# A change to a kernel

A Trainium2 kernel in raw Bass. Each change is traced through the code before it is run; then its result is given, and at the end why.

## The inputs

From the reference program:

~~~python
D_MODEL = 1024
BATCH = 1
SEQ = 256
DEPTH = 2
GRID_W = 64
CTX_LEN = 256
N_MOD = 9
D_FF = 2816
RMS_EPS = 1e-6
NEG_INF = -1e30
ROPE_THETA = 10000.0
N_MIX_GROUPS = 4
GROUP_W = D_MODEL // N_MIX_GROUPS
MIX_W = N_MIX_GROUPS * GROUP_W
MLA_HEADS = 4
MLA_NOPE = 64
MLA_ROPE = 32
MLA_V = GROUP_W // MLA_HEADS
MLA_Q_LORA = 256
MLA_KV_LORA = 128
MLA_QBLK = 128
NAT_HEADS = 4
NAT_HD = GROUP_W // NAT_HEADS
NAT_KR = 8
NAT_KC = 16
GDN_HEADS = 4
GDN_DK = 64
GDN_DV = GROUP_W // GDN_HEADS
GDN_CHUNK = 64
SSM_HEADS = 4
SSM_P = GROUP_W // SSM_HEADS
SSM_GROUPS = 2
SSM_STATE = 128
SSM_CHUNK = 128
CONV_K = 5
MLA_COLS = MLA_Q_LORA + MLA_KV_LORA + MLA_ROPE
NAT_COLS = 3 * GROUP_W
GDN_QK = GDN_HEADS * GDN_DK
GDN_QKV = 2 * GDN_QK + GDN_HEADS * GDN_DV
GDN_COLS = GDN_QKV + GROUP_W + 4 * GDN_HEADS
SSM_XBC = GROUP_W + 2 * SSM_GROUPS * SSM_STATE
SSM_COLS = GROUP_W + SSM_XBC + 2 * SSM_HEADS
IN_COLS = MLA_COLS + NAT_COLS + GDN_COLS + SSM_COLS
~~~

The reference program's inputs, by name, type and shape:

~~~text
x: float32 [1, 256, 1024]
c: float32 [1, 1024]
ctx: float32 [1, 256, 1024]
c_ctx: float32 [1024]
w_mod: float32 [2, 1024, 9216]
b_mod: float32 [2, 9216]
norm_g: float32 [2, 6, 1024]
ffn1_w1: float32 [2, 1024, 2816]
ffn1_w3: float32 [2, 1024, 2816]
ffn1_w2: float32 [2, 2816, 1024]
ffn2_w1: float32 [2, 1024, 2816]
ffn2_w3: float32 [2, 1024, 2816]
ffn2_w2: float32 [2, 2816, 1024]
w_in: float32 [2, 1024, 3256]
w_out: float32 [2, 1024, 1024]
mla_gq: float32 [2, 256]
mla_gkv: float32 [2, 128]
mla_wuq: float32 [2, 256, 384]
mla_wukv: float32 [2, 128, 512]
mla_gout: float32 [2, 256]
nat_rpb: float32 [2, 4, 15, 31]
nat_gout: float32 [2, 256]
gdn_conv_w: float32 [2, 5, 768]
gdn_a_log: float32 [2, 2, 4]
gdn_dt_bias: float32 [2, 2, 4]
gdn_gnorm: float32 [2, 64]
ssm_conv_w: float32 [2, 5, 768]
ssm_conv_b: float32 [2, 768]
ssm_a_log: float32 [2, 2, 4]
ssm_dt_bias: float32 [2, 2, 4]
ssm_d: float32 [2, 4]
ssm_gnorm: float32 [2, 256]
~~~

## The kernel

This version passes the check below. Parts that the changes do not touch are left out, as marked.

~~~python
from contextlib import ExitStack
import numpy as np
import concourse.bass as bass
from concourse import mybir
F32 = mybir.dt.float32
F32R = mybir.dt.float32r
ALU = mybir.AluOpType
ACT = mybir.ActivationFunctionType
AX = mybir.AxisListType.X
P = 128
RING = 4
SLOT = 8 * 272
# ... lines 13 to 23 left out
def constants(grid_w, window, theta, rope, lat):
# ... lines 25 to 44 left out
    pos = np.arange(lat)
# ... lines 46 to 57 left out
    for d in range(2):
        for level, s in enumerate(LEVELS):
            size = 1 << s
# ... lines 61 to 66 left out
def trunk(nc, out, consts, x, c, ctx, c_ctx, w_mod, b_mod, norm_g, ffn1_w1, ffn1_w3, ffn1_w2,
# ... lines 68 to 70 left out
    LAYERS, D, _ = w_in.shape
    KC = D // P
    FF = ffn1_w1.shape[2]
    FB = FF // P
    LAT, CTX = x.shape[1], ctx.shape[1]
    T = LAT + CTX
    HALF = CTX
# ... lines 78 to 81 left out
    NT = T // P
    MLA_SCALE, NAT_SCALE, GDN_SCALE = 96 ** -0.5, 64 ** -0.5, 64 ** -0.5
    PARTS = 2
    HB = FB // PARTS
    MOD_PIECES = NMOD * D // 256
    PAIRS = FB // 2
    IN_PIECES = [[(1184, 256)], [(1440, 256)], [(1696, 256)], [(1952, 272)], [(2224, 256), (3248, 8)],
                 [(2480, 256)], [(2736, 256)], [(2992, 256)], [(0, 256)], [(256, 160)], [(416, 256)],
# ... lines 90 to 108 stand in the diff
        stages += [((name, l, 0), count, True) for name, count in ffn_pieces(l, 0)]
        stages += [(("in", l), len(IN_PIECES), True), (("mix", l), MOD_PLAN["mix", l], False),
                   (("out", l), OUT_PIECES, True)]
        stages += [((name, l, 1), count, True) for name, count in (ffn_pieces(l, 1) if l < LAYERS - 1 else LAST_PIECES)]
    PIECES, SPLIT, SPLIT_PIECE = {}, [], []
    def next_piece(name, is_split):
        PIECES.setdefault(name, []).append(len(SPLIT))
        SPLIT.append(len(SPLIT_PIECE) if is_split else None)
        if is_split:
            SPLIT_PIECE.append(len(SPLIT) - 1)
# ... lines 119 to 126 stand in the diff
    MOD_FIRST, MOD_PIECE = {}, []
    for place, count in MOD_PLAN.items():
# ... lines 129 to 139 stand in the diff
    for place, count in MOD_PLAN.items():
        if place[0] == "mix":
            in_attention, in_levels, in_scan, after_scan = MIX_PIECES[place[1]]
            parts = [in_attention, in_levels] + [1] * (in_scan + after_scan)
        else:
            parts = [4, count - 4] if place == ("ffn0", 0) else [count]
        for part in parts:
# ... lines 147 to 149 left out
    assert sum(count for _, count in MOD_GROUPS) == LAYERS * MOD_PIECES
    def group_of(g):
        return next((i, first, count) for i, (first, count) in enumerate(MOD_GROUPS) if first <= g < first + count)
    def ends_group(g):
        _, first, count = group_of(g)
        return g == first + count - 1
    es = ExitStack()
    with es:
# ... lines 158 to 162 left out
        uT = sb("uT", [P, KC, T])
# ... lines 164 to 168 left out
        ring = sb("ring", [P, RING, SLOT])
# ... lines 170 to 184 left out
        ps = [es.enter_context(nc.psum_tensor(f"bank{b}", [P, 512], F32)) for b in range(8)]
        sems = {}
        def sem(name):
            if name not in sems:
                sems[name] = es.enter_context(nc.semaphore(name))
            return sems[name]
# ... lines 191 to 195 left out
        def view(at, *shape, parts=slice(0, P)):
            n = int(np.prod(shape))
            v = arena[parts, at:at + n]
            if len(shape) == 1:
                return v
            names = "abcd"[:len(shape)]
            return v.rearrange(f"p ({' '.join(names)}) -> p {' '.join(names)}",
                               **{k: s for k, s in zip(names, shape)})
        def rounded(name, at, *shape):
            return nc.alloc_sbuf_tensor_at(name, [P, *shape], F32R, offset=arena_at + 4 * at)
        uh, ul = rounded("uh", 0, KC, T), rounded("ul", 4096, KC, T)
        wh, wl = rounded("wh", 8192, 2, 2048), rounded("wl", 12288, 2, 2048)
        hh, hl = rounded("hh", 16384, HB, T), rounded("hl", 22016, HB, T)
        uTh, ul_in = rounded("uTh", ARENA, KC, T), rounded("ul_in", 15488, KC, T)
        wh_in, wl_in = rounded("wh_in", 19584, 2, SLOT), rounded("wl_in", 23936, 2, SLOT)
        hh_last, hl_last = rounded("hh_last", 16384, FB, LAT), rounded("hl_last", 22016, FB, LAT)
# ... lines 212 to 217 stand in the diff
        convT = view(0, 12, T)
        zgG = view(6144, NT, 272)
# ... lines 220 to 285 left out
        spare = [view(at, 2048) for at in (20480, 22528, 24576, 10240, 14336)]
# ... lines 287 to 296 left out
        weights_landed = [sem(f"weights_landed{s}") for s in range(RING)]
# ... lines 298 to 312 left out
        pieces_done, mods_done = sem("pieces_done"), sem("mods_done")
        wh_ready, wl_ready = sem("wh_ready"), sem("wl_ready")
        uh_ready, ul_ready = sem("uh_ready"), sem("ul_ready")
# ... lines 316 to 322 stand in the diff
        rows_out, rows_moved, meaned = sem("rows_out"), sem("rows_moved"), sem("meaned")
        hh_ready, hl_ready = sem("hh_ready"), sem("hl_ready")
        row_copied, row_turned, mod_copied = sem("row_copied"), sem("row_turned"), sem("mod_copied")
# ... lines 326 to 330 left out
        w1_done, silu_done, gated = sem("w1_done"), sem("silu_done"), sem("gated")
# ... lines 332 to 355 left out
        def unit_done(last, n):
            last.then_inc(pieces_done if n in IN_LAST_UNIT else proj_ready, 1)
# ... lines 358 to 367 left out
        GATE_CREDIT = 2
# ... lines 369 to 382 left out
            return (l, j + 1) if j < 2 else (l + 1, 0)
        def tiles_of(hs):
# ... lines 385 to 391 stand in the diff
        def pre_order(p):
            return order_of(p - 1) if p else (0, 1, 2, 3)
# ... lines 394 to 397 left out
            return ps[4 + pos if i == 0 else pos + (6 if len(order_of(q)) == 2 else 0)]
# ... lines 399 to 405 stand in the diff
            return sum(kept_over(i) + 2 * len(order_of(i)) - (2 if i % 3 == 1 else 1) for i in range(q))
# ... lines 407 to 417 stand in the diff
        def wait_ended(eng, q, b):
            count = len(order_of(q))
            if q % 3 == 1 and b == 2 * count - 2:
                eng.wait_ge(pieces_done, SPLIT[last_down(q)] - 1)
            elif b == 2 * count - 1:
                eng.wait_ge(pieces_done, SPLIT[last_down(q)] + 1)
            elif q % 3 == 1:
                eng.wait_ge(y_ended, ended_before(q) + b // 2 + 1 + (count - 1) * (b % 2))
            else:
                eng.wait_ge(y_ended, ended_before(q) + kept_over(q) + b + 1)
        def half_blocks(p):
            if p == 0:
                return [(h, m) for m in range(KC) for h in range(2)]
            order = pre_order(p)
# ... lines 432 to 452 left out
        def u_slot(p, n):
            i = n % U_SLOTS
# ... lines 455 to 462 stand in the diff
            h, m = half_blocks(p)[n]
# ... lines 464 to 471 stand in the diff
            return sum(half_stats(i) for i in range(q))
        def stat_junk(q):
            return view(24672 if q % 3 == 1 else 0, 2, 512)
# ... lines 475 to 481 stand in the diff
            place = (f"gap{j}", l)
            if place not in MOD_PLAN:
                return [None] * GAP_MODS
            assert MOD_PLAN[place] == GAP_MODS
# ... lines 486 to 508 left out
        def lane_steps(l, p):
# ... lines 510 to 517 stand in the diff
            return len(mix_mods(l)[3]) == 0
# ... lines 519 to 528 left out
        def _(sp):
            def piece(n, srcs):
                if n >= RING:
                    before = SPLIT[n - RING]
                    if before is None:
                        sp.wait_ge(mods_done, MOD_PIECE.index(n - RING) + 1)
                    else:
                        sp.wait_ge(wl_ready, before + 1)
                for dst, src in srcs:
                    sp.dma_start(dst, src).then_inc(weights_landed[n % RING], 16)
            def cols(n, k, w):
                return ring[:, n % RING, 0:k * w].rearrange("p (k w) -> p k w", k=k)
            def mod_piece(g):
                l, p = column_of(g)
                n = MOD_PIECE[g]
                src = rows(w_mod[l])[:, :, p * 256:(p + 1) * 256]
                piece(n, [(cols(n, KC, 256)[:, h:h + 4, :], src[:, h:h + 4, :]) for h in (0, 4)])
# ... lines 546 to 580 left out
            def ffn(l, f, w1, w3, w2):
                for part in range(PARTS):
                    up = up_srcs(rows(w1[l]), rows(w3[l]), part)
                    for j, n in enumerate(PIECES[f"up{part}", l, f]):
                        piece(n, up(j, n))
                        if j == 0:
# ... lines 587 to 594 stand in the diff
                            rows_write(3 * l + 2 * f)
# ... lines 596 to 602 stand in the diff
            sp.dma_start(cst[:, C_DIR:C_END], consts[:, C_DIR:C_END]).then_inc(head_in, 16)
            sp.dma_start(crow[0:8, :], c_ctx.rearrange("(k p) -> k p", p=P)).then_inc(head_in, 16)
            sp.dma_start(crow[8:16, :], c[0].rearrange("(k p) -> k p", p=P)).then_inc(head_in, 16)
            for t in range(NT):
                src = (ctx if t < 2 else x)[0, (t % 2) * P:(t % 2 + 1) * P, :]
                sp.dma_start(x_rows[:, t, :, :].rearrange("p i n -> p (i n)"), src).then_inc(sem("x_in"), 16)
# ... lines 609 to 640 left out
            def ffn_last(l, w1, w3, w2):
                for part in range(PARTS):
                    up = up_srcs(rows(w1[l]), rows(w3[l]), part)
# ... lines 644 to 698 left out
        def _(pe):
# ... lines 700 to 717 left out
            def mod_turn(g, bank):
                i, _, count = group_of(g)
                pe.wait_ge(row_copied, i + 1)
                columns = bank[:, 256:256 + 4 * count].rearrange("p (j b v) -> p j b v", b=2, v=2)
                for b in range(2):
                    turned = pe.matmul(columns[:, :, b, :], mod_row[:, b * P:(b + 1) * P],
                                       cst[:, C_SEL:C_SEL + 2 * count], start=True, stop=True)
                turned.then_inc(row_turned, 1)
            def mod_product(g, bank):
                _, first, count = group_of(g)
# ... lines 728 to 735 left out
                if g == first and first:
                    pe.wait_ge(mod_copied, first)
                for k in range(KC):
                    at = slice(32 * (k % 4), 32 * (k % 4) + 32)
                    own = 30 + 32 * k - 2 * (g - first)
                    product = pe.matmul(bank[at, 256:512], scT[:, own:own + 32], weights[:, k * 256:(k + 1) * 256],
                                        start=g == first and k < 4, stop=g == first + count - 1 and k >= 4)
                product.then_inc(mods_done, 1)
            def mod_group(g, bank):
                _, first, count = group_of(g)
# ... lines 746 to 748 left out
            def turn(p, pos):
                q, order = p - 1, pre_order(p)
                half, t = pos // 2, order[pos]
                pe.wait_ge(x_scaled, NT + tiles_before(q) + pos + 1)
                if len(order) == NT:
                    pe.wait_ge(y_sq, 2 * tiles_before(q) + 4 * half + 4)
                    pe.wait_ge(y_read, 2 * tiles_before(q) + 4 * half + 4)
                for m in range(KC):
                    at = (m % 2) * HALF + (t % 2) * P
                    last = pe.transpose(turn_bank(p, half, m)[:, at:at + P],
# ... lines 759 to 765 stand in the diff
                    mod_group(gap_mods(l, j)[0], ps[GAP_BANK])
            def split_product(bank, w_parts, x_parts, first, last):
                (w_hi, w_lo), (x_hi, x_lo) = w_parts, x_parts
# ... lines 769 to 771 left out
            def first_piece():
                def blocks(first, last):
                    for k in range(first, last):
                        for n in (2 * k, 2 * k + 1):
                            wait_low(pe, 0, n)
                        for g in range(2):
                            ws = slice((g * KC + k) * P, (g * KC + k + 1) * P)
                            done = split_product(ps[g][:, :], (wh[:, 0, ws], wl[:, 0, ws]), (uh[:, k, :], ul[:, k, :]),
                                                 k == 0, k == KC - 1)
                            if k == KC - 1:
                                done.then_inc((w1_done, pieces_done)[g], 1)
# ... lines 783 to 786 left out
            def up_piece(p, n, j, t0, fresh):
                b = SPLIT[n] % 2
                blocks_of = half_blocks(p)
                if fresh:
                    order = [(g, k, h, KC * i + k) for i, h in enumerate([blocks_of[i][0] for i in range(0, len(blocks_of), KC)])
                             for k in range(KC) for g in range(2)]
                else:
# ... lines 794 to 799 stand in the diff
                    last = split_product(ps[2 * (j % 2) + g][:, ts], (wh[:, b, ws], wl[:, b, ws]),
                                         (uh[:, k, ts], ul[:, k, ts]), k == 0, k == KC - 1)
                    if k == KC - 1 and (not fresh or at >= len(order) - 2):
                        last.then_inc((w1_done, pieces_done)[g], 1)
            def ffn(l, f):
                i, q = 2 * l + f, 3 * l + 2 * f
                order = order_of(q)
                for part in range(PARTS):
                    g0 = FB * i + HB * part
                    for j, n in enumerate(PIECES[f"up{part}", l, f]):
                        pe.wait_ge(wl_ready, SPLIT[n] + 1)
                        pe.wait_ge(gated, g0 + j - 1 + GATE_CREDIT)
                        if part and j < 2:
                            pe.wait_ge(part_moved, moved_before(q) + 2 * j + 2)
# ... lines 814 to 818 left out
                            gap_group(*((l, 1) if f else (l - 1, 2)))
# ... lines 820 to 833 stand in the diff
                        moved = b < kept_over(q)
                        return split_product(ps[b][:, :], (hh[:, k, ts], hl[:, k, ts]),
                                             (wh[:, buf, ws], wl[:, buf, ws]), k == 0 and (part == 0 or moved),
                                             k == HB - 1 and (part == 1 or moved))
# ... lines 838 to 867 stand in the diff
                    kind, j, c0, w, dest = UNITS[n]
                    t0, t1 = first_of(l, dest), T
                    if half is not None:
                        t0, t1 = half * HALF, (half + 1) * HALF
                    if gates_only(l, dest):
# ... lines 873 to 879 stand in the diff
                    ts = slice(kind * P, (kind + 1) * P)
                    return split_product(bank[:, 0:w], (uTh[:, k, ts], ul_in[:, k, ts]), w_parts,
                                         k == 0, k == KC - 1)
                pe.wait_ge(wl_ready, SPLIT[PIECES["in", l][0]] + 1)
                ways = [pre_order(p)[0] // 2, pre_order(p)[2] // 2]
# ... lines 885 to 890 stand in the diff
                            if k == KC - 1 and h == used[-1]:
# ... lines 892 to 894 left out
                for n in range(2, NU):
                    j = UNITS[n][1]
                    if j != UNITS[n - 1][1]:
                        pe.wait_ge(wl_ready, SPLIT[PIECES["in", l][j]] + 1)
# ... lines 899 to 1071 left out
                def turn(u):
                    _, t, _ = units[u]
                    pe.wait_ge(sem("att_exp"), u0 + u + 1)
                    if u >= 2:
                        pe.wait_ge(sem("att_turned_copied"), u0 + u - 1)
                    for b in range(keys(t)):
                        last = pe.transpose(ps[4 + u % 2][:, b * P:(b + 1) * P],
                                            prob(l, u)[:, b * P:(b + 1) * P], ident)
                    last.then_inc(sem("att_turned"), 1)
# ... lines 1081 to 1363 left out
                def product(n, j, b, t, i):
                    k, buf = 2 * j + b, SPLIT[n] % 2
                    if t == 0 and i == 0:
                        pe.wait_ge(hl_ready, g0 + k + 1 + GATE_CREDIT)
                    ts, ws = slice(t * P, (t + 1) * P), slice(b * D + i * 512, b * D + i * 512 + 512)
                    return split_product(ps[LAST_BANK + 2 * t + i][:, :], (hh_last[:, k, ts], hl_last[:, k, ts]),
                                         (wh[:, buf, ws], wl[:, buf, ws]), k == 0, k == FB - 1)
# ... lines 1371 to 1411 left out
        def _(act):
# ... lines 1413 to 1427 left out
            def mod_row_out(g, bank):
                i, first, count = group_of(g)
                act.wait_ge(mods_done, first + count)
                if i:
                    act.wait_ge(row_turned, i)
                A(mod_row[:, :], bank[:, 256:512], ACT.Copy).then_inc(row_copied, 1)
            def mod_column_out(g, bank):
                i, first, count = group_of(g)
                act.wait_ge(row_turned, i + 1)
                turned = bank[:, 256:256 + 4 * count]
                if first < KC:
                    m = column_of(first)[1]
                    dst = modT[:, 0, 0:2 * KC, :].rearrange("p (s m) v -> p s m v", s=2)[:, :, 2 * m:2 * m + 2, :]
                    src = turned.rearrange("p (j b v) -> p j b v", b=2, v=2)
                else:
                    dst = modT[:, :, :, :].rearrange("p l m v -> p (l m) v")[:, 2 * first:2 * (first + count), :]
                    src = turned.rearrange("p (m v) -> p m v", v=2)
                A(dst, src, ACT.Copy).then_inc(mod_copied, count)
# ... lines 1446 to 1448 left out
            def round_piece(n, floats, high=wh):
                act.wait_ge(weights_landed[n % RING], 32 * (n // RING + 1))
                if SPLIT[n] >= 2:
                    act.wait_ge(pieces_done, SPLIT[n] - 1)
                A(high[:, SPLIT[n] % 2, 0:floats], ring[:, n % RING, 0:floats], ACT.Copy).then_inc(wh_ready, 1)
            def y_stat(q, pos):
# ... lines 1455 to 1462 left out
                for b in (2 * pos, 2 * pos + 1):
# ... lines 1464 to 1468 left out
                    A(junk[:, b % 2, :], y, ACT.Square, accum_out=column(Y_ACC, b)).then_inc(y_sq, 1)
# ... lines 1470 to 1474 left out
            def x_stat(p, pos):
                order, junk = pre_order(p), stat_junk(p - 1 if p else 0)
                t, std_at = order[pos], column(X_STD, pos)
                base = 2 * tiles_before(p - 1) if p else 0
                if p == 0 or pos < len(order) - 1:
                    if p:
                        act.wait_ge(x_updated, base + 2 * pos + 2)
                    link(A(junk, x_rows[:, t, :, :], ACT.Square, accum_out=column(X_ACC, 2 * pos)))
                    A(std_at, column(X_ACC, 2 * pos), ACT.Sqrt, bias=epsc[:, 0:1], scale=1.0 / D).then_inc(x_rooted, 1)
                    return
                for i in range(2):
                    act.wait_ge(x_updated, base + 2 * pos + i + 1)
                    last = A(junk[:, i, :], x_rows[:, t, i, :], ACT.Square, accum_out=column(X_ACC, 2 * pos + i))
                    if i == 0:
                        last.then_inc(x_halved, 1)
                link(last)
                act.wait_ge(meaned, means_before(p))
                A(std_at, column(X_ACC, 2 * pos + 1), ACT.Sqrt, bias=column(X_MEAN, pos), scale=1.0 / D
                  ).then_inc(x_rooted, 1)
            def load_sqrt():
# ... lines 1495 to 1501 stand in the diff
                blocks_of = half_blocks(p)
                def made(n):
# ... lines 1504 to 1507 left out
                    act.wait_ge(x_turned, tiles_before(p - 1) + 2 * (n // KC) + 2)
                    if n >= U_SLOTS:
                        wait_low(act, p, n - U_SLOTS)
                    A(u_slot(p, n), turned_at(p, n), ACT.Identity, scale=gpre[:, j, m, h:h + 1],
                      bias=modT[:, l, 3 * j * KC + m, h:h + 1]).then_inc(u_acted, 1)
                for n, (h, m) in enumerate(blocks_of):
                    if p == 0 and n == 4:
                        mod_group(4, ps[7])
                    if p == 0 and n == 12:
# ... lines 1517 to 1542 stand in the diff
                if gap_mods(l, j)[0] is not None:
                    mod_group(gap_mods(l, j)[0], ps[GAP_BANK])
            def ffn(l, f):
                t0 = 0
# ... lines 1547 to 1553 stand in the diff
                            round_piece(up[j + 1], 2048)
                        else:
                            round_piece(down[0], sizes[0] * D)
                        act.wait_ge(w1_done, g0 + j + 1)
                        act.wait_ge(hl_ready, g0 + j - 1 + GATE_CREDIT)
# ... lines 1559 to 1577 stand in the diff
                            act.wait_ge(y_ended, ended_before(q) + b + 1)
                            A(uT[:, b, :], ps[b][:, :], ACT.Copy).then_inc(part_moved, 1)
                    else:
                        round_next(l, 2 * f)
            def proj(l):
# ... lines 1583 to 1594 left out
                for n, (kind, j, c0, w, (to, b)) in enumerate(UNITS):
# ... lines 1596 to 1599 left out
                    scale = 1.0
# ... lines 1601 to 1607 left out
                    elif to in ("cT", "nqkT"):
                        t0 = first_of(l, (to, b))
                        dst, src = {"cT": cT, "nqkT": nqkT}[to][:, b, t0:T], bank[:, t0:T]
                        scale = NAT_SCALE if to == "nqkT" and b < 2 else 1.0
# ... lines 1612 to 1908 left out
        def _(dve):
# ... lines 1910 to 1970 left out
            def blocks_of_norm(p, first=0, last=None):
                l, j = divmod(p, 3)
                high, low = high_low(p)
                blocks_of = half_blocks(p)
                def made(n):
# ... lines 1976 to 1982 left out
                    else:
                        dve.wait_ge(x_turned, tiles_before(p - 1) + 2 * (n // KC) + 2)
                    if n >= U_SLOTS:
                        wait_low(dve, p, n - U_SLOTS)
                    TS(u_slot(p, n), turned_at(p, n), gpre[:, j, m, h:h + 1], modT[:, l, 3 * j * KC + m, h:h + 1],
                       ALU.mult, ALU.add).then_inc(u_made, 1)
                def lowered(n):
# ... lines 1990 to 1994 left out
                    TT(low[:, m, at], u_slot(p, n), high[:, m, at].bitcast(F32), ALU.subtract).then_inc(low_ready, 1)
                return made, lowered
            def first_made(p):
                made, _ = blocks_of_norm(p)
                for n in range(DVE_AHEAD):
                    made(n)
            def prenorm_blocks(p, ahead):
# ... lines 2002 to 2005 left out
                for n in range(count):
                    if n + DVE_AHEAD < count:
                        made(n + DVE_AHEAD)
                    lowered(n)
# ... lines 2010 to 2018 stand in the diff
            def mean(kind, acc, pos):
                TS(column(kind, pos), column(acc, 2 * pos), 1.0 / D, EPS, ALU.mult, ALU.add).then_inc(meaned, 1)
            def gap(q):
                p, order, base, kept = q + 1, order_of(q), 2 * tiles_before(q), kept_over(q)
                def read(b):
                    pos, i = divmod(b, 2)
                    if b < kept:
                        wait_ended(dve, q, b)
                        TT(uT[:, b, :], uT[:, b, :], ps[b][:, :], ALU.add).then_inc(y_read, 1)
# ... lines 2028 to 2036 left out
                def update(pos):
                    dve.wait_ge(y_rooted, tiles_before(q) + pos + 1)
                    link(V.reciprocal(column(Y_INV, pos), column(Y_STD, pos)))
                    for b in (2 * pos, 2 * pos + 1):
                        if b < kept:
                            dve.wait_ge(row_gained, moved_before(q) + b + 1)
                        else:
                            dve.wait_ge(y_read, base + b + 1)
                        x = x_rows[:, order[pos], b % 2, :]
                        STT(x, gained_at(q, b), column(Y_INV, pos), x, ALU.mult, ALU.add).then_inc(x_updated, 1)
                def last_mean():
                    dve.wait_ge(x_halved, p)
                    mean(X_MEAN, X_ACC, len(order) - 1)
                dve.wait_ge(rows_moved, 64 * (q + 1))
                for b in range(3):
# ... lines 2052 to 2069 stand in the diff
            def ffn(l, f):
                t0 = 0
# ... lines 2072 to 2078 stand in the diff
                            split_rest(up[j + 1], 2048)
                        else:
                            split_rest(down[0], sizes[0] * D)
                        dve.wait_ge(pieces_done, SPLIT[up[j]] + 1)
                        dve.wait_ge(silu_done, g0 + j + 1)
                        ht = silu_t[:, j % 2, t0:T]
                        TT(ht, ht, ps[2 * (j % 2) + 1][:, t0:T], ALU.mult).then_inc(gated, 1)
                        dve.wait_ge(hh_ready, g0 + j + 1)
                        TT(hl[:, j, t0:T], ht, hh[:, j, t0:T].bitcast(F32), ALU.subtract).then_inc(hl_ready, 1)
# ... lines 2088 to 2286 left out
                def scale(p):
                    mx, t, h = units[2 * p]
                    dve.wait_ge(sem("att_spread"), u0 // 2 + p + 1)
                    link(V.tensor_copy(att_scale, ps[6][:, P:2 * P]))
                    TT(att_o[:, 2 * mx + h // 2, t * P:(t + 1) * P], ps[6][:, 0:P], att_scale, ALU.mult
                       ).then_inc(sem("att_out"), 1)
# ... lines 2293 to 2576 left out
        def _(pool):
# ... lines 2578 to 2582 left out
            def heads(a):
# ... lines 2584 to 2597 stand in the diff
                for b in range(kept_over(q)):
                    pos, i = divmod(b, 2)
                    pool.wait_ge(y_read, 2 * tiles_before(q) + b + 1)
                    G.tensor_tensor(gained_at(q, b), uT[:, b, :], gate_rows[2 * (order_of(q)[pos] // 2) + i], ALU.mult
                                    ).then_inc(row_gained, 1)
            def lows(p):
                high, low = high_low(p)
# ... lines 2605 to 2705 left out
            G.memset(scT[:, :], 0.0).then_inc(sem("const_set"), 1)
# ... lines 2707 to 2716 stand in the diff
                G.memset(cin[:, :, :, 258:260], 0.0).then_inc(pads_zero, 1)
# ... lines 2718 to 2749 left out
                place_inverse(l, 2)
# ... lines 2751 to 2757 stand in the diff
        'mla_gout', 'nat_rpb', 'nat_gout', 'gdn_conv_w', 'gdn_a_log', 'gdn_dt_bias', 'gdn_gnorm',
# ... lines 2759 to 2776 left out
~~~

## The check

Each version is built for the chip and then run in the instruction-level simulator with its race detector on. The run must end, and the outputs must be finite and agree with the reference within bounds. A version can fail by a data race, a semaphore race, a deadlock, NaN or inf, wrong values, a read of memory that it has not written, or a refusal by the build. The simulator fills memory that was never written with NaN and refuses most reads of bytes that still belong to an earlier tile.

## Change 1, to the kernel above

~~~diff
--- before.py
+++ after.py
@@ -90,19 +90,17 @@
                  [(672, 256)], [(928, 256)]]
     IN_WIDTH = [sum(w for _, w in ranges) for ranges in IN_PIECES]
     OUT_PIECES = D // 256
-    DOWN_BLOCKS = {True: (2, 2, 2, 2, 1, 1, 1), False: (2, 2, 2, 2, 1, 2)}
-    def down_blocks(l, f, part):
-        return DOWN_BLOCKS[(l, f, part) == (LAYERS - 1, 0, 0)]
+    DOWN_BLOCKS = (2, 2, 1, 2, 2, 2)
     def ffn_pieces(l, f):
         return [(f"{way}{part}", count) for part in range(PARTS)
-                for way, count in (("up", HB), ("down", len(down_blocks(l, f, part))))]
+                for way, count in (("up", HB), ("down", len(DOWN_BLOCKS)))]
     LAST_PIECES = [("up0", HB), ("up1", HB), ("down", PAIRS)]
-    MOD_PLAN = {("start", 0): 2, ("start1", 0): 1, ("spare", 0): 5, ("ffn0", 0): 8, ("ffn1", 0): 4, ("gap0", 0): 3, ("mix", 0): 27, ("gap1", 0): 3,
+    MOD_PLAN = {("start", 0): 2, ("start1", 0): 1, ("spare", 0): 5, ("ffn0", 0): 12, ("gap0", 0): 3, ("mix", 0): 27, ("gap1", 0): 3,
                 ("gap2", 0): 3, ("gap0", 1): 3, ("mix", 1): 10, ("gap1", 1): 3}
     assert sum(MOD_PLAN.values()) == LAYERS * MOD_PIECES
     stages = [(("start", 0), MOD_PLAN["start", 0], False)]
-    MOD_SLOTS = {"ffn0": (1, 2, 3, 4, 6, 7, 8, 9), "ffn1": (1, 2, 3, 4)}
-    MOD_AFTER = {("up0", 0, 0): ("ffn0", 0), ("up1", 0, 0): ("ffn1", 0)}
+    MOD_SLOTS = (1, 2, 3, 4, 6, 6, 7, 7, 8, 8, 9, 9)
+    MOD_AFTER = {("up0", 0, 0): ("ffn0", 0)}
     GAP_BEFORE = {("up0", 0, 0): ("start1", 0), ("in", 0): ("gap0", 0), ("up0", 0, 1): ("gap1", 0), ("up0", 1, 0): ("gap2", 0),
                   ("in", 1): ("gap0", 1), ("up0", 1, 1): ("gap1", 1)}
     for l in range(LAYERS):
@@ -119,8 +117,9 @@
     for name, count, is_split in stages:
         for j in range(count):
             next_piece(name, is_split)
-            if name in MOD_AFTER and j in MOD_SLOTS[MOD_AFTER[name][0]]:
-                next_piece(MOD_AFTER[name], False)
+            if name in MOD_AFTER:
+                for _ in range(MOD_SLOTS.count(j)):
+                    next_piece(MOD_AFTER[name], False)
             if name in GAP_BEFORE and j == 0:
                 for _ in range(MOD_PLAN[GAP_BEFORE[name]]):
                     next_piece(GAP_BEFORE[name], False)
@@ -129,11 +128,11 @@
         MOD_FIRST[place] = len(MOD_PIECE)
         MOD_PIECE += PIECES.get(place, [None] * count)
     FIRST_PIECES = [PIECES[name][0] for name in PIECES if name[0] in ("up0", "in")]
-    def ffn_mod(l, f, part, j):
+    def ffn_mods(l, f, part, j):
         place = MOD_AFTER.get((f"up{part}", l, f))
-        if place is None or j not in MOD_SLOTS[place[0]]:
-            return None
-        return MOD_FIRST[place] + MOD_SLOTS[place[0]].index(j)
+        if place is None:
+            return []
+        return [MOD_FIRST[place] + i for i, at in enumerate(MOD_SLOTS) if at == j]
     FFN_MOD_BANK = 4
     MIX_PIECES = ((15, 8, 4, 0), (2, 4, 4, 0))
     MOD_GROUPS, at = [], 0
@@ -212,6 +211,7 @@
         x_rows = xT[:, :, :].rearrange("p (t i) n -> p t i n", i=2)
         y_last = uT[:, 4:8, :].rearrange("p (t i) n -> p t i n", t=2)
         x_hat = view(16384, KC, T)
+        wh_first, wl_first = rounded("wh_first", 2048, 1, 2048), rounded("wl_first", 6144, 1, 2048)
         gate_rows = (mlaw[:, 0:512], mlaw[:, 512:1024],
                      gates[:, :, :, :].rearrange("p a t n -> p (a t n)")[:, 0:512], view(28672, 512))
         silu_t = view(27648, 2, T)
@@ -316,7 +316,6 @@
         ul_pool, post_ready = sem("ul_pool"), sem("post_ready")
         y_ended, part_moved, y_read, y_sq = sem("y_ended"), sem("part_moved"), sem("y_read"), sem("y_sq")
         row_gained, y_rooted, x_rooted = sem("row_gained"), sem("y_rooted"), sem("x_rooted")
-        x_inverted = sem("x_inverted")
         x_updated, x_halved, x_scaled, x_turned = sem("x_updated"), sem("x_halved"), sem("x_scaled"), sem("x_turned")
         u_made, u_acted, high_ready = sem("u_made"), sem("u_acted"), sem("high_ready")
         low_ready, low_pool = sem("low_ready"), sem("low_pool")
@@ -385,7 +384,7 @@
             return [2 * h + i for h in hs for i in range(2)]
         POST_BANK = 5
         NORMS = 3 * LAYERS
-        U_SLOTS, U_AHEAD, DVE_AHEAD = 6, 2, 4
+        U_SLOTS, U_AHEAD, DVE_AHEAD = 5, 2, 3
         ACT_BLOCKS, POOL_BLOCKS = (4, 5, 6, 7), (1, 3)
         def order_of(q):
             return {3 * LAYERS - 2: (2, 3), 3 * LAYERS - 3: (2, 3, 0, 1)}.get(q, (0, 1, 2, 3))
@@ -399,7 +398,7 @@
         def turn_bank(p, half, m):
             return ps[((0, 1, 4, 5), (2, 3, 6, 7))[half][m // 2] if p == 2 else 4 * half + m // 2]
         def kept_over(q):
-            return 0 if q % 3 == 1 else 5 if q == 0 else 4
+            return 0 if q % 3 == 1 else 4
         def tiles_before(q):
             return sum(len(order_of(i)) for i in range(q))
         def ended_before(q):
@@ -407,11 +406,13 @@
         def moved_before(q):
             return sum(kept_over(i) for i in range(q))
         def gained_at(q, b):
-            return view(4096, KC, T)[:, b, :] if q % 3 == 0 or (q % 3 == 2 and b < 4) else uT[:, b, :]
+            return view(4096, 4, T)[:, b, :] if q % 3 != 1 and b < 4 else uT[:, b, :]
         def scaled_at(q, pos):
-            if q % 3 == 0 or (q % 3 == 2 and pos < 2):
-                return view(4096, KC, T)[:, 2 * pos:2 * pos + 2, :]
+            if q % 3 != 1 and pos < 2:
+                return view(4096, 4, T)[:, 2 * pos:2 * pos + 2, :]
             return uT[:, 2 * pos:2 * pos + 2, :]
+        def by_tile(q):
+            return q % 3 == 0
         def last_down(q):
             l, j = divmod(q, 3)
             return PIECES["out", l][-1] if j == 1 else PIECES["down1", l, j // 2][-1]
@@ -455,8 +456,8 @@
             if p == 0:
                 return view(26624, U_SLOTS, HALF)[:, i, :]
             if p % 3 == 1:
-                return view(1024, U_SLOTS, HALF)[:, i, :]
-            return silu_t[:, i // 2, (i % 2) * HALF:(i % 2 + 1) * HALF] if i < 4 else view(29184, 2, HALF)[:, i - 4, :]
+                return view(29184, 4, HALF)[:, i, :] if i < 4 else view(28288, HALF)
+            return silu_t[:, i // 2, (i % 2) * HALF:(i % 2 + 1) * HALF] if i < 4 else view(29184, HALF)
         def high_low(p):
             return (uTh, ul_in) if p % 3 == 1 else (uh, ul)
         def turned_at(p, n):
@@ -464,8 +465,6 @@
             if p == 0:
                 return x_hat[:, m, h * HALF:(h + 1) * HALF]
             return turn_bank(p, n // KC, m)[:, (m % 2) * HALF:(m % 2 + 1) * HALF]
-        def scaled_before(p):
-            return sum(len(pre_order(i)) - 1 for i in range(1, p))
         def half_stats(q):
             return 1 + sum(2 * pos + 2 > kept_over(q) for pos in range(len(order_of(q))))
         def means_before(q):
@@ -475,7 +474,7 @@
         Y_ACC, X_ACC, Y_MEAN, X_MEAN, Y_STD, X_STD, Y_INV, X_INV = 0, 8, 16, 20, 24, 28, 32, 36
         def column(kind, i):
             return stat[:, kind + i:kind + i + 1]
-        LAST_BANK = 4
+        LAST_BANK, LAST_TURN_AT = 4, 2
         LAST_ORDER = [(t, i) for t in range(2) for i in range(2)]
         GAP_BANK, GAP_MODS = 6, 3
         def gap_mods(l, j):
@@ -510,8 +509,6 @@
             each = LANE_STEPS[l]
             return range(each * (p - 2), min(each * (p - 1), 31)) if 2 <= p < lane_pairs(l) else ()
         def mods_before(l, f, part):
-            if part == 0 and (l, f) == (0, 0):
-                return MOD_FIRST["ffn1", 0]
             after_place = {(0, 0): ("gap0", 0), (0, 1): ("gap2", 0), (1, 0): ("gap0", 1)}
             return MOD_FIRST[after_place[l, f]]
         def early_out(l):
@@ -587,8 +584,8 @@
                             mod_pieces(GAP_BEFORE.get((f"up{part}", l, f)))
                         if (l, f, part, j) == (0, 0, 0, 0):
                             spare_mods()
-                        if ffn_mod(l, f, part, j) is not None:
-                            mod_piece(ffn_mod(l, f, part, j))
+                        for g in ffn_mods(l, f, part, j):
+                            mod_piece(g)
                         if (l, f, part) == (0, 0, 0) and 2 <= j < 8:
                             params(j - 2)
                         if part == 1 and j == 2:
@@ -596,7 +593,7 @@
                         if part == 1 and j == 4:
                             rows_read(3 * l + 2 * f)
                     k = part * HB
-                    for n, count in zip(PIECES[f"down{part}", l, f], down_blocks(l, f, part)):
+                    for n, count in zip(PIECES[f"down{part}", l, f], DOWN_BLOCKS):
                         piece(n, down_srcs(rows(w2[l]), range(k, k + count), n))
                         k += count
             sp.dma_start(cst[:, 0:C_TRI], consts[:, 0:C_TRI]).then_inc(head_in, 16)
@@ -759,7 +756,8 @@
                                         scaled_at(q, pos)[:, m // 4, (m % 4) * P:(m % 4 + 1) * P], ident)
                 last.then_inc(x_turned, 1)
             def prenorm(p):
-                for pos in range(len(pre_order(p))):
+                order = pre_order(p)
+                for pos in range(1 if by_tile(p - 1) else 0, 3 if len(order) == NT else 2):
                     turn(p, pos)
             def gap_group(l, j):
                 if gap_mods(l, j)[0] is not None:
@@ -794,6 +792,8 @@
                     order = [(g, k, None, None) for g in range(2) for k in range(KC)]
                 for at, (g, k, h, low) in enumerate(order):
                     if fresh and g == 0:
+                        if low == LAST_TURN_AT and len(pre_order(p)) == NT:
+                            turn(p, NT - 1)
                         wait_low(pe, p, low)
                     ts = slice(h * HALF, (h + 1) * HALF) if fresh else slice(t0, T)
                     ws = slice((g * KC + k) * P, (g * KC + k + 1) * P)
@@ -820,14 +820,11 @@
                         if (l, f, part, j) == (0, 0, 0, SETUP_AFTER):
                             pe.wait_ge(params_in, 16 * PARAM_DMAS)
                             setup_params(1, ps[POST_BANK])
-                        g = ffn_mod(l, f, part, j)
-                        if g is not None:
-                            if part:
-                                pe.wait_ge(part_moved, moved_before(q) + kept_over(q))
+                        for g in ffn_mods(l, f, part, j):
                             mod_product(g, ps[FFN_MOD_BANK])
-                        before = ffn_mod(l, f, part, j - 1)
-                        if before is not None and ends_group(before):
-                            mod_turn(before, ps[FFN_MOD_BANK])
+                        for g in ffn_mods(l, f, part, j - 1):
+                            if ends_group(g):
+                                mod_turn(g, ps[FFN_MOD_BANK])
                     def product(n, k, at, b):
                         buf, t = SPLIT[n] % 2, order[b // 2]
                         ts, ws = slice(t * P, (t + 1) * P), slice(at * D + (b % 2) * 512, at * D + (b % 2) * 512 + 512)
@@ -838,30 +835,44 @@
                     k = 0
                     if part == 0 and (l, f) == (0, 0):
                         pe.wait_ge(sem("params_act"), 2)
-                    for n, count in zip(PIECES[f"down{part}", l, f], down_blocks(l, f, part)):
+                    def block_of(n, k, at):
+                        pe.wait_ge(hl_ready, g0 + k + 1 + GATE_CREDIT)
+                        for b in (5, 7, 6, 2, 3, 4, 0, 1):
+                            if k == 0 and b == (6 if (l, f) != (0, 0) else 4):
+                                pe.wait_ge(mod_copied, mods_before(l, f, part))
+                            if k == 0 and b == 2:
+                                pe.wait_ge(gated, g0 + HB - 1 + GATE_CREDIT)
+                            if k == 0 and b == 0:
+                                pe.wait_ge(gated, g0 + HB + GATE_CREDIT)
+                            last = product(n, k, at, b)
+                        return last
+                    down = PIECES[f"down{part}", l, f]
+                    for n, count in zip(down[:-2], DOWN_BLOCKS[:-2]):
                         pe.wait_ge(wl_ready, SPLIT[n] + 1)
-                        if k + count < HB:
-                            for at in range(count):
-                                pe.wait_ge(hl_ready, g0 + k + at + 1 + GATE_CREDIT)
-                                for b in (5, 7, 6, 2, 3, 4, 0, 1):
-                                    if k + at == 0 and b == (6 if (l, f) != (0, 0) else 4):
-                                        pe.wait_ge(mod_copied, mods_before(l, f, part))
-                                    if k + at == 0 and b == 2:
-                                        pe.wait_ge(gated, g0 + HB - 1 + GATE_CREDIT)
-                                    if k + at == 0 and b == 0:
-                                        pe.wait_ge(gated, g0 + HB + GATE_CREDIT)
-                                    last = product(n, k + at, at, b)
+                        for at in range(count):
+                            last = block_of(n, k, at)
+                            k += 1
+                        last.then_inc(pieces_done, 1)
+                    before, n = down[-2:]
+                    pe.wait_ge(wl_ready, SPLIT[before] + 1)
+                    last = block_of(before, k, 0)
+                    if not (part and by_tile(q)):
+                        block_of(before, k + 1, 1).then_inc(pieces_done, 1)
+                    pe.wait_ge(wl_ready, SPLIT[n] + 1)
+                    pe.wait_ge(hl_ready, g0 + HB + GATE_CREDIT)
+                    for b in range(8):
+                        if part and by_tile(q):
+                            last = product(before, k + 1, 1, b)
+                            if b == 7:
+                                last.then_inc(pieces_done, 1)
+                        for at in range(2):
+                            last = product(n, k + 2 + at, at, b)
+                        if b == 7:
                             last.then_inc(pieces_done, 1)
-                        else:
-                            pe.wait_ge(hl_ready, g0 + HB + GATE_CREDIT)
-                            for b in range(8):
-                                for at in range(count):
-                                    last = product(n, k + at, at, b)
-                                if b == 7:
-                                    last.then_inc(pieces_done, 1)
-                                elif part or b < kept_over(q):
-                                    last.then_inc(y_ended, 1)
-                        k += count
+                        elif part or b < kept_over(q):
+                            last.then_inc(y_ended, 1)
+                        if b == 6 and part and by_tile(q):
+                            turn(q + 1, 0)
             def proj(l):
                 p = 3 * l + 1
                 def product(n, k, half=None):
@@ -873,7 +884,7 @@
                         c0, w = 256, w - 256
                     bank, pw, b = ps[n % 4], IN_WIDTH[j], SPLIT[PIECES["in", l][j]] % 2
                     ws = slice(k * pw + c0, k * pw + c0 + w)
-                    w_parts = (wh[:, 0, ws], wl[:, 0, ws]) if j == 0 else (wh_in[:, b, ws], wl_in[:, b, ws])
+                    w_parts = (wh_first[:, 0, ws], wl_first[:, 0, ws]) if j == 0 else (wh_in[:, b, ws], wl_in[:, b, ws])
                     if kind == "fm":
                         return split_product(bank[0:w, t0:t1], w_parts, (uTh[:, k, t0:t1], ul_in[:, k, t0:t1]),
                                              k == 0, k == KC - 1)
@@ -885,6 +896,8 @@
                 used = [h for h in ways if h >= first_of(l, UNITS[0][4]) // HALF]
                 for h in used:
                     for k in range(KC):
+                        if h == ways[0] and k == LAST_TURN_AT:
+                            turn(p, NT - 1)
                         wait_low(pe, p, KC * ways.index(h) + k)
                         for n in range(2):
                             last = product(n, k, h)
@@ -1495,7 +1508,13 @@
                 A(small[:, 60:61], epsc[:, 0:1], ACT.Sqrt)
             def round_next(l, j):
                 l2, j2 = after(l, j)
-                round_piece((PIECES["in", l2] if j2 == 1 else PIECES["up0", l2, j2 // 2])[0], 2048)
+                if j2 == 1:
+                    n = PIECES["in", l2][0]
+                    act.wait_ge(weights_landed[n % RING], 32 * (n // RING + 1))
+                    act.wait_ge(pieces_done, SPLIT[PIECES["up1", l2, 0][-1]] + 1)
+                    A(wh_first[:, 0, :], ring[:, n % RING, 0:2048], ACT.Copy).then_inc(wh_ready, 1)
+                else:
+                    round_piece(PIECES["up0", l2, j2 // 2][0], 2048)
             def prenorm_blocks(p):
                 l, j = divmod(p, 3)
                 high, _ = high_low(p)
@@ -1517,26 +1536,25 @@
                         mod_group(6, ps[6])
                     made(n + U_AHEAD)
                     wait_u(act, p, n)
+                    if p % 3 == 1 and n == KC // 2:
+                        act.wait_ge(x_turned, tiles_before(p - 1) + NT)
                     A(high[:, m, h * HALF:(h + 1) * HALF], u_slot(p, n), ACT.Copy).then_inc(high_ready, 1)
-            def scale(p, pos):
-                act.wait_ge(x_inverted, scaled_before(p) + pos + 1)
-                A(scaled_at(p - 1, pos), x_rows[:, pre_order(p)[pos], :, :], ACT.Copy, scale=column(X_INV, pos)
-                  ).then_inc(x_scaled, 1)
             def gap(q):
                 y_stat(q, 0)
-                y_stat(q, 1)
-                x_stat(q + 1, 0)
                 if len(order_of(q)) == NT:
+                    if not kept_over(q):
+                        y_stat(q, 1)
+                    x_stat(q + 1, 0)
+                    if kept_over(q):
+                        y_stat(q, 1)
                     y_stat(q, 2)
-                    scale(q + 1, 0)
                     x_stat(q + 1, 1)
                     y_stat(q, 3)
-                    scale(q + 1, 1)
                     x_stat(q + 1, 2)
-                    scale(q + 1, 2)
                     x_stat(q + 1, 3)
                 else:
-                    scale(q + 1, 0)
+                    y_stat(q, 1)
+                    x_stat(q + 1, 0)
                     x_stat(q + 1, 1)
                 prenorm_blocks(q + 1)
             def gap_group(l, j):
@@ -1547,7 +1565,7 @@
                 i, q = 2 * l + f, 3 * l + 2 * f
                 for part in range(PARTS):
                     up, down = PIECES[f"up{part}", l, f], PIECES[f"down{part}", l, f]
-                    sizes = down_blocks(l, f, part)
+                    sizes = DOWN_BLOCKS
                     g0 = FB * i + HB * part
                     for j in range(HB):
                         if j < HB - 1:
@@ -1559,19 +1577,20 @@
                         A(silu_t[:, j % 2, t0:T], ps[2 * (j % 2)][:, t0:T], ACT.Silu).then_inc(silu_done, 1)
                         act.wait_ge(gated, g0 + j + 1 + GATE_CREDIT)
                         A(hh[:, j, t0:T], silu_t[:, j % 2, t0:T], ACT.Copy).then_inc(hh_ready, 1)
-                        before, g = ffn_mod(l, f, part, j - 1), ffn_mod(l, f, part, j)
-                        if before is not None and ends_group(before):
-                            mod_column_out(before, ps[FFN_MOD_BANK])
-                        if g is not None and ends_group(g):
-                            mod_row_out(g, ps[FFN_MOD_BANK])
+                        for g in ffn_mods(l, f, part, j - 1):
+                            if ends_group(g):
+                                mod_column_out(g, ps[FFN_MOD_BANK])
+                        for g in ffn_mods(l, f, part, j):
+                            if ends_group(g):
+                                mod_row_out(g, ps[FFN_MOD_BANK])
                         if part == 0 and j == 0:
                             gap_group(*((l, 1) if f else (l - 1, 2)))
                         if (l, f, part, j) == (0, 0, 0, SETUP_AFTER):
                             setup_params()
-                    if part == PARTS - 1:
-                        load_sqrt()
-                    for n, size in zip(down[1:], sizes[1:]):
+                    for at, (n, size) in enumerate(zip(down[1:], sizes[1:])):
                         round_piece(n, size * D)
+                        if part == PARTS - 1 and at == 0:
+                            load_sqrt()
                     if part + 1 < PARTS:
                         round_piece(PIECES[f"up{part + 1}", l, f][0], 2048)
                         for b in range(kept_over(q)):
@@ -2010,9 +2029,6 @@
             def scale(p, pos):
                 before = NT + tiles_before(p - 1) if p else 0
                 dve.wait_ge(x_rooted, before + pos + 1)
-                if p and pos < len(pre_order(p)) - 1:
-                    V.reciprocal(column(X_INV, pos), column(X_STD, pos)).then_inc(x_inverted, 1)
-                    return
                 link(V.reciprocal(column(X_INV, pos), column(X_STD, pos)))
                 TS(scaled_at(p - 1 if p else 0, pos), x_rows[:, pre_order(p)[pos], :, :], column(X_INV, pos), None, ALU.mult
                    ).then_inc(x_scaled, 1)
@@ -2052,18 +2068,21 @@
                     read(b)
                 update(0)
                 read(3)
-                update(1)
-                scale(p, 0)
                 if len(order) == NT:
+                    scale(p, 0)
+                    update(1)
                     read(4)
                     read(5)
                     update(2)
+                    scale(p, 1)
                     read(6)
-                    scale(p, 1)
                     read(7)
                     update(3)
                     scale(p, 2)
                     first_made(p)
+                else:
+                    update(1)
+                    scale(p, 0)
                 last_mean()
                 scale(p, len(order) - 1)
                 prenorm_blocks(p, len(order) == NT)
@@ -2072,7 +2091,7 @@
                 i, q = 2 * l + f, 3 * l + 2 * f
                 for part in range(PARTS):
                     up, down = PIECES[f"up{part}", l, f], PIECES[f"down{part}", l, f]
-                    sizes = down_blocks(l, f, part)
+                    sizes = DOWN_BLOCKS
                     g0 = FB * i + HB * part
                     for j in range(HB):
                         if j < HB - 1:
@@ -2584,14 +2603,13 @@
                 return a.rearrange("p (h n) -> p h n", h=NH)
             def blocks(a):
                 return a.rearrange("p (b n) -> p b n", b=2)
-            def split_first(n, floats, parts=(wh, wl)):
+            def split_first(n, floats, b, parts, step):
                 pool.wait_ge(wh_ready, SPLIT[n] + 1)
                 pool.wait_ge(wl_ready, SPLIT[n])
                 high, low = parts
-                b = SPLIT[n] % 2
-                for c in range(0, floats, 256):
-                    last = G.tensor_tensor(low[:, b, c:c + 256], ring[:, n % RING, c:c + 256],
-                                           high[:, b, c:c + 256].bitcast(F32), ALU.subtract)
+                for c in range(0, floats, step):
+                    last = G.tensor_tensor(low[:, b, c:c + step], ring[:, n % RING, c:c + step],
+                                           high[:, b, c:c + step].bitcast(F32), ALU.subtract)
                 last.then_inc(wl_ready, 1)
             def gain_rows(q):
                 pool.wait_ge(rows_moved, 64 * (q + 1))
@@ -2707,10 +2725,10 @@
             for l in range(LAYERS):
                 if l:
                     gain_rows(3 * l - 1)
-                    split_first(PIECES["up0", l, 0][0], 2048)
+                    split_first(PIECES["up0", l, 0][0], 2048, SPLIT[PIECES["up0", l, 0][0]] % 2, (wh, wl), 256)
                 lows(3 * l)
+                split_first(PIECES["in", l][0], 2048, 0, (wh_first, wl_first), 2048)
                 gain_rows(3 * l)
-                split_first(PIECES["in", l][0], 2048)
                 lows(3 * l + 1)
                 pool.wait_ge(pieces_done, SPLIT[PIECES["in", l][0]] + 1)
                 G.memset(cin[:, :, :, 0:2], 0.0)
@@ -2751,7 +2769,7 @@
                 place_inverse(l, 3)
                 meet()
                 scan(l)
-                split_first(PIECES["up0", l, 1][0], 2048)
+                split_first(PIECES["up0", l, 1][0], 2048, SPLIT[PIECES["up0", l, 1][0]] % 2, (wh, wl), 2048)
                 lows(3 * l + 2)
 _INS = ['x', 'c', 'ctx', 'c_ctx', 'w_mod', 'b_mod', 'norm_g', 'ffn1_w1', 'ffn1_w3', 'ffn1_w2',
         'ffn2_w1', 'ffn2_w3', 'ffn2_w2', 'w_in', 'w_out', 'mla_gq', 'mla_gkv', 'mla_wuq', 'mla_wukv',
~~~

### Trace

1. Hunks in order.
- `DOWN_BLOCKS` becomes one tuple. `ffn1` is folded into `ffn0` (12 pieces), and `ffn_mods` returns lists.
- `wh_first` at 2048 and `wl_first` at 6144 are new. `x_inverted` is dropped.
- `U_SLOTS` is 5, `DVE_AHEAD` 3, and `kept_over(0)` 4.
- `gained_at`, `scaled_at` and `u_slot` move.
- Turn 0 moves into the down loop, and the last turn into `up_piece` and `proj`.
- PE down products are reordered.
- `round_next` writes `wh_first`.
- ACT gets a wait at block 4, loses its `scale`, and its gap is reordered. `load_sqrt` moves.
- The DVE gap is reordered. Pool splits `in` first, before `gain_rows`.

2. Do the counts agree? 2+2+1+2+2+2 = 11 = HB. The plan gives start 2, start1 1, spare 5, ffn0 12, so gap0 begins at 20. The old 8+4 had the same total, so the sum assertion holds.

3. Mod slots: j=1..4 carry g=8..11, and j=6,7,8,9 carry pairs 12..19. The groups are [4,8]. Group one ends at g=11 and is turned at j=5. Group two starts at j=6 behind `mod_copied` 12, which ACT supplies in its iteration 5. Its last piece is g=19 at j=9, turned at j=10, the last trip. In `own`, the largest shift is 2*7=14, leaving 16, which is legal. The turned columns are 256..288. Bank 4 is then taken by down product b=4, behind `mod_copied >= 20`. That count is reached.

4. Can the four-slot ring stall? The sequence is up6, m12, m13, up7, m14, m15, up8. Piece up8 needs m13 consumed, which PE does after up piece 6. ACT asks for up8 in iteration 7, and PE at j=6 needs `gated` only for earlier trips. At the end, up10 needs m17, consumed at PE j=8. No cycle.

5. PE down loop. `down[:-2]` covers sizes 2,2,1,2, so k=0..6. `before` holds k=7,8 and the last piece 9,10. In the by-tile case k=8 is postponed into the b loop. Each bank gets 8, then 9 and 10, with stop at 10. `pieces_done` rises once for `before` at b=7 and once for the last piece. Does someone need `before` released sooner? The last down rounding needs only `SPLIT[n] - 1`, the release of the piece before `before`. The next rounding, in piece 0, would have been stuck in `wh`, but it goes to `wh_first` with `pieces_done, SPLIT[...up1...][-1] + 1`. In piece 1 waits for every down piece, which also protects hh under `wh_in`.

6. Are the `wh_first` bytes free? 2048..4096 is uh blocks 4..7, and 6144..8192 is ul blocks 4..7. The quoted wait covers all up1 products. Pool's write of `wl_first` follows `wh_ready`, hence the same wait. `gained_at` and `scaled_at` use 4096..6144 and junk uses 0..1024: disjoint. Reads in `proj` follow `wl_ready` for in piece 0. The old `wh[:, 0, ws]` needed even parity. With down pieces one fewer, layer 1's in piece 0 is index 119, odd, but `wh_first` has one slot and both writer and reader use index 0.

7. Could a projection output overwrite `wh_first` early? `convT` spans 0..6144. The cin pad memset waits `pieces_done` for in piece 0. `zgG` at 6144 takes its columns from a later piece. Where cin lies is left out, so unit 0's store cannot be placed.

8. Turn 0 inside the down loop, q=0: issued after b=6, it writes banks 0..3. `turn` waits `y_sq` 4 and `y_read` 4, so all four banks are drained. Does that need b=7? DVE reads 0..2, updates 0, reads 3 and scales 0. ACT runs y_stat 0, x_stat 0, y_stat 1. Each needs only b up to 3 and Pool's gained rows. Pool now waits first for the in piece 0 split. ACT rounds it at the end of `ffn`, and `wl_ready` for the last down piece comes from DVE before its gap. That last rounding does not need `before` done. The chain closes without b=7.

9. Rest of the gap: DVE update 1, reads 4 and 5, update 2, scale 1, against ACT y2, x1, y3, x2, x3. Scale 1 needs x_stat 1, which needs `x_updated` 4: done. Scale 2 needs x_stat 2, after update 2. `first_made` needs two turns, and turn 1 needs scale 1. For q=1 ACT does y1 before x0, and read 3 is already issued when DVE waits in scale 0. For q=4 the order y0,y1,x0,x1 meets update 0, update 1, scale 0.

10. Last turn. In `proj`, at k=2 PE has waited for lows 0 and 1 only. Those need scale 3 issued on DVE, then made 3 and lowered 0, none needing turn 3. ACT's wait at n=4 for `x_turned` NT comes after highs 0..3, so no cycle. For layer 1, `ways` is [1,0], and way 1 is in `used` on either value of `first_of`. Banks for p=1 and 4 are 4..7, while early products use 0 and 1. Are banks 0 and 1 drained? They hold blocks 0..3, and DVE issues made 3 before lowered 0, so low 0 implies it.

11. `uTh` starts at ARENA. If uT follows there, highs 4..7 land on `scaled_at` positions 2 and 3, and the new ACT wait protects exactly those. Highs 0..3 land on the kept rows, whose readers precede the updates.

12. In `up_piece` the test takes `low == 2`. For p=5 the order has two tiles and `prenorm` turns both. For p=2 turn 3 writes banks 2,3,6,7, while products are in 0 and 1. For p=0, `first_piece` is separate.

13. U slots for p=1: 29184..30208 and 28288..28544. `wl_in` ends at 23936+4352 = 28288, and gate rows are 28672..29184. Slot 4 lies in `silu_t`, read last before the gap. ARENA's size is left out. Reuse: made(n) waits low n-5. DVE at n waits low n-2 and ACT at n waits low n-3, both already producible.

14. x_scaled counts: all four scales are now on DVE, and turns wait `NT + tiles_before(q) + pos + 1`. `half_stats(0)` is 3 with 5 or 4 kept. No leftover `x_inverted` wait is printed.

15. Weighing: no fault is found. The riskiest access is ACT's write of `wh_first` over uh while down products run, closed by the `pieces_done` wait on the last up1 piece. The unseen placement of cin and the arena's end leave some doubt. The forecast is a pass.

Verdict before the run: it passes the check (chance of passing: 80 in 100).

### Result

The version passed the check. It also gave the right result on a Trainium2 chip.

## Why change 1 passed

A near version failed with a data race:

~~~text
RaceCondition: Single-core race (core 0)
WRITE(uTh_57) without proper synchronization with prior op READ(uT) which is PE instruction #1810, but this WRITE is only synchronized with PE instructions through #1809.
Prior Instruction I-2885 :  PE Matmult wait:S[y_read]>=8 out=[dt.float32@bank4_set:[[512, 128], [1, 128]]] in=[dt.float32@cst_set:[[2214, 128], [1, 128]], dt.float32@uT_set+2048:[[4096, 128], [1, 128]]] start_tensor_calc=True stop_tensor_calc=True is_transpose=True tile_size=(128, 128) tile_position=(0, 0) 
[cut]
~~~

From that version to this one:

~~~diff
--- before.py
+++ after.py
@@ -1537,10 +1537,15 @@
                     made(n + U_AHEAD)
                     wait_u(act, p, n)
+                    if p % 3 == 1 and n == KC // 2:
+                        act.wait_ge(x_turned, tiles_before(p - 1) + NT)
                     A(high[:, m, h * HALF:(h + 1) * HALF], u_slot(p, n), ACT.Copy).then_inc(high_ready, 1)
             def gap(q):
                 y_stat(q, 0)
                 if len(order_of(q)) == NT:
+                    if not kept_over(q):
+                        y_stat(q, 1)
                     x_stat(q + 1, 0)
-                    y_stat(q, 1)
+                    if kept_over(q):
+                        y_stat(q, 1)
                     y_stat(q, 2)
                     x_stat(q + 1, 1)
~~~

The easiest place to break is the overlay of `uTh` on `uT`. For p=1, `scaled_at(0, 2)` is `uT[:, 4:6, :]`, and PE's turn 2 reads it. ACT writes high blocks in order, and blocks 4 to 7 land on `uT` blocks 4 to 7.

In its first half, ACT's `made` waits only for `x_turned` 2, which covers turns 0 and 1. The added `act.wait_ge(x_turned, tiles_before(p - 1) + NT)` at `n == KC // 2` asks for 4. That covers turns 2 and 3 before block 4 is written. It closes no cycle: turn 3 stands before the `wait_low` of k=2, and lows 0 and 1 need only highs 0 and 1.

The near version lacks that wait. Its message names a read of `uT_set+2048`, which is 4 × 512, into bank 4 under `y_read>=8`. With output offset 0 that is t=2, m=0 of turn 2, so the message and the code agree. The writer's engine is not printed; it is likely ACT's `high` copy. The other differing lines only move `y_stat(q, 1)` for q=1 and have no part in this q=0 pair.

The rule, from code and message: a write over an alias of bytes that another engine reads needs a wait that covers the last read of those bytes. Turns 0 and 1 read their scaled rows in the arena at 4096, not in `uT` blocks 0 to 3.

The trace in hindsight. The forecast was right. Step 11 decided it: it placed highs 4 to 7 on positions 2 and 3 and named the new ACT wait. Recounted: gap0 starts at 20, layer 1's `in` piece 0 has split index 34 + 13 + 4 + 34 + 34 = 119, and `half_stats(0)` is 3. Step 11 rested on a guess, "If uT follows there"; the message confirms the overlay. Step 15 ranked the `wh_first` write as riskiest, although the wait of step 11 is the one a near run shows to be needed. Step 7 left cin's place open and step 13 the arena's end, both in left-out lines; the simulator pass shows no race or overrun there, and the chip result was right.

To carry over. When the last transpose is moved behind the start of the next stage, list which buffer blocks it and the turn before it read, and check that the engine overwriting an alias of those blocks waits for the full transpose count, not only for the half it consumes.
